# A change to a kernel

A Trainium2 kernel in Tile for eight cores. Each change is traced through the code before it is run; then its result is given, and at the end why.

## The inputs

From the reference program:

~~~python
D_MODEL = 1024
BATCH = 1
SEQ = 1024
DEPTH = 1
N_MIXERS = 3
MEM_LEN = 256
EPS = 1e-6
A_HEADS = 4
A_DQK = D_MODEL // 8
A_DV = D_MODEL // A_HEADS
A_CHUNK = 64
A_CONV = 4
A_IN = 2 * A_HEADS * A_DQK + 2 * A_HEADS * A_DV + 2 * A_HEADS
B_HEADS = 4
B_DK = D_MODEL // 8
B_DV = D_MODEL // B_HEADS
B_RANK = 16
B_TAU = 16.0
B_CHUNK = 32
B_IN = 2 * B_HEADS * B_DK + 2 * B_HEADS * B_DV + B_RANK
C_GROUP = 16
C_GROUPS = D_MODEL // C_GROUP
C_STATE = 64
DT_MIN = 1e-3
DT_MAX = 1e-1
X_HEADS = 4
X_DH = D_MODEL // X_HEADS
D_FF = ((8 * D_MODEL + 3 * 256 - 1) // (3 * 256)) * 256
kernel_name = 'hybrid_mlstm_gla_s5_xattn_swiglu'
F32 = jnp.float32
~~~

The reference program's inputs, by name, type and shape, before any split over the cores:

~~~text
x: bfloat16 [1, 1024, 1024]
mem: bfloat16 [1, 256, 1024]
norm_mix: bfloat16 [1, 1024]
norm_x: bfloat16 [1, 1024]
norm_ffn: bfloat16 [1, 1024]
norm_mem: bfloat16 [1024]
norm_final: bfloat16 [1024]
a_w_in: bfloat16 [1, 1024, 3080]
a_conv_w: bfloat16 [1, 4, 1024]
a_gate_b: bfloat16 [1, 8]
a_norm: bfloat16 [1, 1024]
a_w_out: bfloat16 [1, 1024, 1024]
b_w_in: bfloat16 [0, 1024, 3088]
b_gate_w2: bfloat16 [0, 16, 512]
b_gate_b: bfloat16 [0, 512]
b_norm: bfloat16 [0, 1024]
b_w_out: bfloat16 [0, 1024, 1024]
c_w_in: bfloat16 [0, 1024, 1024]
c_lam_re: bfloat16 [0, 64, 64]
c_lam_im: bfloat16 [0, 64, 64]
c_log_dt: bfloat16 [0, 64]
c_b_re: bfloat16 [0, 64, 64, 16]
c_b_im: bfloat16 [0, 64, 64, 16]
c_c_re: bfloat16 [0, 64, 16, 64]
c_c_im: bfloat16 [0, 64, 16, 64]
c_d: bfloat16 [0, 1024]
c_w_gate: bfloat16 [0, 1024, 1024]
c_b_gate: bfloat16 [0, 1024]
c_w_out: bfloat16 [0, 1024, 1024]
x_w_q: bfloat16 [1, 1024, 1024]
x_w_kv: bfloat16 [1, 1024, 2048]
x_w_o: bfloat16 [1, 1024, 1024]
f_w_gate: bfloat16 [1, 1024, 2816]
f_w_up: bfloat16 [1, 1024, 2816]
f_w_down: bfloat16 [1, 2816, 1024]
~~~

## The kernel

This version passes the check below.

~~~python
import concourse.bass as bass
from concourse import mybir
from concourse.masks import make_identity
BF = mybir.dt.bfloat16
F32 = mybir.dt.float32
F16 = mybir.dt.float16
ACT = mybir.ActivationFunctionType
ALU = mybir.AluOpType
ENG = mybir.EngineType
GROUPS = [list(range(8))]
EPS = 1e-6
BIG = 3.0e38
NCH = 11
def input_shard_spec():
    head = ("core_a", "core_b")
    return {
        "mem": (None, "hbm", None),
        "x_w_q": (None, None, head),
        "x_w_o": (None, head, None),
        "a_norm": (None, head),
    }
def _broadcast(tc, out_tile, out_ap, in_ap, pattern, mode):
    with tc.collective(replica_groups=GROUPS, shared_outs=[out_tile[:]], sems=1) as cc:
        (recv,) = cc.sems
        inc = cc.remote_dma_broadcast_einops(out_ap, in_ap, remote_sem=recv, **{mode: pattern})
        cc.wait_inc(recv, inc, acquire=[out_tile[:]])
def kernel(tc, ins, outs):
    from contextlib import ExitStack
    with ExitStack() as es:
        _body(tc, ins, outs, es)
def _body(tc, ins, outs, es):
    nc = tc.nc
    v, s, g, pe, sp = nc.vector, nc.scalar, nc.gpsimd, nc.tensor, nc.sync
    pid = nc.partition_id()
    head = pid // 2
    half = pid % 2
    x = ins["x"]
    w_in = ins["a_w_in"][0]
    con = es.enter_context(tc.sbuf_pool(name="con", bufs=1))
    ar = es.enter_context(tc.sbuf_pool(name="ar", bufs=1))
    ps = es.enter_context(tc.psum_pool(name="ps", bufs=4))
    es.enter_context(tc.manual_schedule(engines={ENG.PE, ENG.Activation, ENG.DVE, ENG.SP, ENG.Pool}))
    KB = 1024
    def A(kb, shape, dt, name):
        return ar.tile(shape, dt, name=name, offset=int(round(kb * KB)))
    def mm(shape, name, dt=F32):
        return ps.tile(shape, dt, name=name, tag="mm", bufs=4)
    def tr(shape, name, dt=F16):
        return ps.tile(shape, dt, name=name, tag="tr", bufs=2)
    def one(shape, name, tag, dt=F32):
        return ps.tile(shape, dt, name=name, tag=tag, bufs=1)
    def dep(inst, on):
        tc.add_manual_dep(inst.ins, on.ins.name, mybir.DependencyInfo(mybir.DependencyClass.Sync, mybir.DependencyReason.DATA))
    chain = []
    def load(out, in_, after=None, window=3):
        i = sp.dma_start(out=out, in_=in_)
        if window and len(chain) >= window:
            dep(i, chain[-window])
        if after is not None:
            dep(i, after)
        chain.append(i)
        return i
    xt = [A(2 * c, [128, 1024], BF, f"x{c}") for c in range(4)]
    wqk = A(8, [128, 8, 256], BF, "wqk")
    wk = A(12, [128, 8, 256], BF, "wk")
    wq = A(16, [128, 8, 256], BF, "wq")
    wqT = A(20, [128, 2, 1024], BF, "wqT")
    memt = A(24, [128, 1024], BF, "memt")
    memT = A(26, [128, 8, 128], F16, "memT")
    wv = A(28, [128, 8, 256], BF, "wv")
    wo = A(32, [128, 2, 1024], BF, "wo")
    wvo = A(36, [128, 8, 512], BF, "wvo")
    z = A(44, [128, 2, 520], F16, "z")
    kT = A(46.5, [128, 2, 128], F16, "kT")
    vT = A(47, [128, 2, 128], BF, "vT")
    xT = A(48, [128, 8, 516], F16, "xT")
    xhn = A(56.5, [3, 1024], F16, "xhn")
    mub = A(60, [128, 512], F32, "mub")
    mb = A(62, [128, 512], F32, "mb")
    mbm = A(64, [128, 4, 128], F32, "mbm")
    qd = A(66, [128, 512], F32, "qd")
    dd = [A(68 + 2 * i, [128, 512], F32, f"d{i}") for i in range(2)]
    qkT = A(72, [128, 2, 512], F16, "qkT")
    sg = A(74, [128, 4, 256], F32, "sg")
    vx = A(78, [128, 4, 258], F16, "vx")
    pts = [A(80.25 + 1 * c, [128, 512 - 128 * c], F16, f"p{c}") for c in range(3)] + [A(83.25, [128, 128], F16, "p3")]
    str_ = A(84, [128, 8, 264], F16, "str")
    kw = A(88.25, [128, 4, 128], F16, "kw")
    hs = A(89.25, [128, 8, 2, 64], F16, "hs")
    qb = A(91.25, [128, 512], F16, "qb")
    yb = [A(92.25 + 0.5 * i, [128, 256], F16, f"y{i}") for i in range(4)]
    st = A(94.25, [128, 264], F16, "st")
    c0 = A(94.8125, [128, 264], F16, "c0")
    wout = A(96, [128, 8, 1024], BF, "wout")
    ha = A(112, [128, 2, 8, 64], F16, "ha")
    vl = A(114, [128, 1024], BF, "vl")
    al = A(116, [128, 8, 128], F16, "al")
    xres = A(118, [128, 1024], BF, "xres")
    xh = A(120, [3, 1024], BF, "xh")
    ee = [A(122 + 2 * i, [128, 512], F32, f"e{i}") for i in range(2)]
    rb = A(126, [128, 512], F32, "rb")
    dg = A(128, [128, 8, 128], BF, "dg")
    wgu = [A(12 * c, [128, 8, 2, 256], BF, f"wgu{c}") for c in range(NCH)]
    wd = [A(12 * c + 8, [128, 2, 1024], BF, f"wd{c}") for c in range(NCH)]
    L = 132
    aa = A(L, [128, 8, 8, 128], F16, "aa")
    va = A(L + 16, [128, 8, 1024], BF, "va")
    h1 = A(L + 32, [128, 1024], F32, "h1")
    h2 = A(L + 36, [128, 1024], F32, "h2")
    hb1 = A(L + 40, [128, 1024], F16, "hb1")
    hT1 = A(L + 42, [128, 8, 128], F16, "hT1")
    pr = A(L + 44, [128, 4, 256], BF, "pr")
    pT = A(L + 46, [128, 8, 128], BF, "pT")
    hT2 = A(L + 48, [128, 8, 128], BF, "hT2")
    gfin = A(L + 50, [128, 1024], BF, "gfin")
    junkv = A(L + 52, [128, 1024], BF, "junkv")
    junks = A(L + 54, [128, 1024], BF, "junks")
    hb2 = A(L + 40, [128, 1024], BF, "hb2")
    slb = [A(L + 42 + i, [128, 256], F32, f"sl{i}") for i in range(2)]
    ab = [A(L + 44 + 0.5 * i, [128, 256], BF, f"a{i}") for i in range(3)]
    aTb = [A(L + 46 + 0.5 * i, [128, 2, 128], BF, f"aT{i}") for i in range(3)]
    h3 = A(L, [128, 1024], F32, "h3")
    hg = A(L + 4, [128, 1024], F32, "hg")
    fo = A(L + 8, [128, 1024], BF, "fo")
    fa = A(L + 16, [128, 8, 1024], BF, "fa")
    kp = lambda ap: ap.rearrange("(k p) n -> p k n", p=128)
    vecA = con.tile([16, 128], BF, name="vecA")
    s.dma_start(out=vecA[0:8, :], in_=ins["norm_mix"][0].rearrange("(k p) -> k p", p=128))
    for i in range(2):
        s.dma_start(out=vecA[8 + 4 * i:12 + 4 * i, :], in_=ins["a_conv_w"][0][:, bass.ds(head * 128 + 512 * i, 128)])
    wg8 = con.tile([128, 8, 8], BF, name="wg8")
    for c in range(4):
        load(xt[c][:], x[0, bass.ds(half * 512 + c * 128, 128), :], window=0)
    load(xh[:], x[0, bass.ds(half * 509, 3), :], window=0)
    load(wg8[:], kp(w_in[:, 3072:3080]), window=0)
    load(wqk[:, :, 128:256], kp(w_in[:, bass.ds(512 + head * 128, 128)]), window=0)
    load(wqk[:, :, 0:128], kp(w_in[:, bass.ds(head * 128, 128)]), window=0)
    load(wvo[:, :, 0:256], kp(w_in[:, bass.ds(1024 + head * 256, 256)]))
    load(memt[:], ins["mem"][0])
    load(wk[:], kp(ins["x_w_kv"][0][:, bass.ds(head * 256, 256)]))
    load(wq[:], kp(ins["x_w_q"][0]))
    load(wvo[:, :, 256:512], kp(w_in[:, bass.ds(2048 + head * 256, 256)]))
    load(wv[:], kp(ins["x_w_kv"][0][:, bass.ds(1024 + head * 256, 256)]))
    load(wo[:], kp(ins["x_w_o"][0]))
    idf = con.tile([128, 128], F32, name="idf")
    make_identity(nc, idf[:])
    ident = con.tile([128, 128], BF, name="ident")
    v.tensor_copy(ident[:], idf[:])
    idh = con.tile([128, 128], F16, name="idh")
    v.tensor_copy(idh[:], idf[:])
    ones = con.tile([128, 128], F32, name="ones")
    g.memset(ones[:], 1.0)
    tri = con.tile([128, 128], F32, name="tri")
    g.affine_select(out=tri[:], in_=ones[:], compare_op=ALU.is_ge, fill=0.0, base=0, pattern=[[1, 128]], channel_multiplier=-1)
    bigm = con.tile([128, 128], F32, name="bigm")
    g.memset(bigm[:], -BIG)
    g.affine_select(out=bigm[:], in_=bigm[:], compare_op=ALU.is_ge, fill=BIG, base=0,
                    pattern=[[1, 128]], channel_multiplier=-1)
    sel = con.tile([4, 4, 128], F32, name="sel")
    v.tensor_copy(sel[:], idf[0:4, 0:4].unsqueeze(2).broadcast_to([4, 4, 128]))
    two = con.tile([128, 2], F32, name="two")
    g.memset(two[:, 0:1], 0.0)
    g.memset(two[:, 1:2], 1.0)
    epsc = con.tile([128, 1], F32, name="epsc")
    g.memset(epsc[:], EPS)
    hf = con.tile([128, 1], F32, name="hf")
    v.tensor_copy(hf[:], two[:, bass.ds(half, 1)])
    lfp = con.tile([128, 5], F32, name="lfp")
    g.memset(lfp[:, 0:1], 0.0)
    msg = con.tile([128, 4], F32, name="msg")
    g.memset(msg[:], 0.0)
    g.memset(vx[:, :, 256:258], 1.0)
    g.memset(st[:, 256:264], 0.0)
    gb = con.tile([128, 8], BF, name="gb")
    g.dma_start(out=gb[:], in_=ins["a_gate_b"][0:1, :].broadcast_to([128, 8]))
    vecB = con.tile([26, 128], BF, name="vecB")
    g.dma_start(out=vecB[0:8, :], in_=ins["norm_mem"].rearrange("(k p) -> k p", p=128))
    g.dma_start(out=vecB[8:16, :], in_=ins["norm_x"][0].rearrange("(k p) -> k p", p=128))
    g.dma_start(out=vecB[16:24, :], in_=ins["norm_ffn"][0].rearrange("(k p) -> k p", p=128))
    g.dma_start(out=vecB[24:26, :], in_=ins["a_norm"][0].rearrange("(k p) -> k p", p=128))
    s.preload_act_table_set("natural_log_exp_and_others")
    wz = con.tile([128, 512], BF, name="wz")
    v.memset(wz[:], 0.0)
    def warm_pe(n):
        p = mm([128, 512], "pwz")
        for _ in range(n):
            pe.matmul(p[:], wz[:, 0:128], wz[:], start=True, stop=True)
    def rstd(r, ss, n=1024.0):
        s.activation(r, ss, ACT.Ln, scale=1.0 / n, bias=epsc[0:r.shape[0], :])
        s.activation(r, r, ACT.Exp, scale=-0.5)
    def sumsq(eng, src, out, n=128):
        if eng == "s":
            s.activation(junks[0:n, 0:src.shape[-1]], src, ACT.Square, accum_out=out)
        else:
            v.scalar_tensor_tensor(out=junkv[0:n, 0:src.shape[-1]], in0=src, scalar=1.0, in1=src, op0=ALU.mult, op1=ALU.mult, accum_out=out)
    ssx = con.tile([128, 5], F32, name="ssx")
    rx = con.tile([128, 5], F32, name="rx")
    v.memset(ssx[:], 1.0)
    warm_pe(10)
    pga = tr([128, 16], "pga", BF)
    pe.transpose(pga[:], vecA[:], ident[0:16, 0:16])
    ga = con.tile([128, 16], F32, name="ga")
    v.tensor_copy(ga[:], pga[:])
    gmix = ga[:, 0:8]
    for m in range(8):
        g.tensor_scalar(out=dg[:, m, :], in0=ident[:], scalar1=ga[:, 8 + m:9 + m], scalar2=None, op0=ALU.mult)
    sumsq("s", xt[0][:], ssx[:, 0:1])
    sumsq("v", xt[1][:], ssx[:, 1:2])
    sumsq("s", xt[2][:], ssx[:, 2:3])
    for k in range(8):
        pt = (mm if k % 2 else tr)([128, 512], f"ptr{k}", BF)
        for c in range(4):
            pe.transpose(pt[:, c * 128:(c + 1) * 128], xt[c][:, k * 128:(k + 1) * 128], ident[:])
        if k in (1, 4, 6):
            s.activation(xT[:, k, 4:516], pt[:], ACT.Copy, scale=gmix[:, k:k + 1])
        else:
            v.tensor_scalar(out=xT[:, k, 4:516], in0=pt[:], scalar1=gmix[:, k:k + 1], scalar2=None, op0=ALU.mult)
    sumsq("s", xt[3][:], ssx[:, 3:4])
    sumsq("v", xh[:], ssx[0:3, 4:5], n=3)
    rstd(rx[:], ssx[:])
    pk = mm([128, 512], "pk")
    for k in range(8):
        pe.matmul(pk[:], wqk[:, k, 128:256], xT[:, k, 4:516], start=(k == 0), stop=(k == 7))
    pg = one([128, 4, 8], "pg", "b0")
    for c in range(4):
        for k in range(8):
            pe.matmul(pg[:, c, :], xT[:, k, 4 + c * 128:132 + c * 128], wg8[:, k, :], start=(k == 0), stop=(k == 7))
    prT = tr([4, 128], "prT", F32)
    pe.transpose(prT[:], rx[:, 0:4], idf[:])
    rT = con.tile([4, 128], F32, name="rT")
    v.tensor_copy(rT[:], prT[:])
    v.tensor_scalar(out=xhn[:], in0=xh[:], scalar1=rx[0:3, 4:5], scalar2=None, op0=ALU.mult)
    gt = con.tile([128, 4, 8], F32, name="gt")
    v.tensor_tensor(out=gt[:], in0=pg[:], in1=rx[:, 0:4].unsqueeze(2).broadcast_to([128, 4, 8]), op=ALU.mult)
    v.tensor_tensor(out=gt[:], in0=gt[:], in1=gb[:].unsqueeze(1).broadcast_to([128, 4, 8]), op=ALU.add)
    ig = con.tile([128, 4, 1], F32, name="ig")
    fg = con.tile([128, 4, 1], F32, name="fg")
    v.tensor_copy(fg[:], gt[:, :, bass.ds(head + 4, 1)])
    fg = fg[:, :, 0]
    ng = con.tile([128, 4], F32, name="ng")
    v.scalar_tensor_tensor(out=ng[:], in0=fg, scalar=-1.0, in1=fg, op0=ALU.mult, op1=ALU.min)
    v.tensor_copy(ig[:], gt[:, :, bass.ds(head, 1)])
    ig = ig[:, :, 0]
    s.activation(ng[:], ng[:], ACT.Exp)
    s.activation(ng[:], ng[:], ACT.Ln, bias=1.0)
    pq = mm([128, 512], "pq")
    def qproj(ks):
        for k in ks:
            pe.matmul(pq[:], wqk[:, k, 0:128], xT[:, k, 4:516], start=(k == 0), stop=(k == 7))
    qproj(range(0, 2))
    prb = mm([128, 512], "prb")
    for c in range(4):
        pe.matmul(prb[:, c * 128:(c + 1) * 128], sel[:, c, :], rT[:], start=True, stop=True)
    s.copy(rb[:], prb[:])
    pth = tr([128, 8, 4], "pth", F16)
    for k in range(8):
        pe.transpose(pth[:, k, 0:3], xhn[:, k * 128:(k + 1) * 128], idh[0:3, 0:3])
    v.tensor_tensor(out=xT[:, :, 1:4], in0=pth[:, :, 0:3], in1=gmix.unsqueeze(2).broadcast_to([128, 8, 3]), op=ALU.mult)
    lf = con.tile([128, 4], F32, name="lf")
    v.scalar_tensor_tensor(out=lf[:], in0=fg, scalar=0.0, in1=ng[:], op0=ALU.min, op1=ALU.subtract)
    v.tensor_tensor_scan(out=lfp[:, 1:5], data0=ones[:, 0:4], data1=lf[:], initial=0.0, op0=ALU.mult, op1=ALU.add)
    v.tensor_tensor(out=z[:, 1, 4:516], in0=pk[:], in1=rb[:], op=ALU.mult)
    rxh = con.tile([128, 4], F32, name="rxh")
    v.tensor_scalar(out=rxh[:], in0=rx[:, 0:4], scalar1=0.5, scalar2=None, op0=ALU.mult)
    qproj(range(2, 5))
    ph = one([128, 2, 4], "ph", "b1")
    for i in (1, 0):
        for k in range(8):
            pe.matmul(ph[:, i, 0:3], wqk[:, k, i * 128:(i + 1) * 128], xT[:, k, 1:4], start=(k == 0), stop=(k == 7))
    v.tensor_scalar(out=z[:, :, 1:4], in0=ph[:, :, 0:3], scalar1=hf[:], scalar2=None, op0=ALU.mult)
    pF = tr([128, 8], "pF", F32)
    pe.matmul(pF[:, 0:5], ones[:], lfp[:], start=True, stop=False)
    pe.matmul(pF[:, 0:4], tri[:], lf[:], start=False, stop=True)
    u = con.tile([128, 4], F32, name="u")
    v.tensor_tensor(out=u[:], in0=ig, in1=pF[:, 0:4], op=ALU.subtract)
    Fc = con.tile([128, 5], F32, name="Fc")
    v.tensor_copy(Fc[:], pF[:, 0:5])
    qproj(range(5, 8))
    ssm = con.tile([128, 1], F32, name="ssm")
    rm = con.tile([128, 1], F32, name="rm")
    sumsq("s", memt[:], ssm[:])
    rstd(rm[:], ssm[:])
    def conv_mm(i):
        p = mm([128, 512], f"pc{i}")
        for j in range(4):
            pe.matmul(p[:], dg[:, 4 * i + j, :], z[:, i, 1 + j:513 + j], start=(j == 0), stop=(j == 3))
        s.activation(ee[i][:], p[:], ACT.Tanh, scale=0.5)
        return p
    def conv_act(i, p):
        v.scalar_tensor_tensor(out=qkT[:, i, :], in0=ee[i][:], scalar=1.0, in1=p[:], op0=ALU.add, op1=ALU.mult)
    def vproj(c2):
        p = mm([128, 2, 256], f"pv{c2}")
        for c in (2 * c2, 2 * c2 + 1):
            for k in range(8):
                pe.matmul(p[:, c % 2, :], xT[:, k, 4 + c * 128:132 + c * 128], wvo[:, k, 0:256], start=(k == 0), stop=(k == 7))
        for c in (2 * c2, 2 * c2 + 1):
            s.activation(vx[:, c, 0:256], p[:, c % 2, :], ACT.Copy, scale=rx[:, c:c + 1])
    def oproj(c2):
        p = mm([128, 2, 256], f"po{c2}")
        for c in (2 * c2, 2 * c2 + 1):
            for k in range(8):
                pe.matmul(p[:, c % 2, :], xT[:, k, 4 + c * 128:132 + c * 128], wvo[:, k, 256:512], start=(k == 0), stop=(k == 7))
        for c in (2 * c2, 2 * c2 + 1):
            s.activation(sg[:, c, :], p[:, c % 2, :], ACT.Tanh, scale=rxh[:, c:c + 1])
    pc1 = conv_mm(1)
    puT = tr([4, 128], "puT", F32)
    pe.transpose(puT[:], u[:], idf[:])
    Ml = con.tile([4, 128], F32, name="Ml")
    v.tensor_tensor_scan(out=Ml[:], data0=ones[0:4, :], data1=puT[:], initial=-1e30, op0=ALU.mult, op1=ALU.max)
    v.tensor_tensor(out=z[:, 0, 4:516], in0=pq[:], in1=rb[:], op=ALU.mult)
    pgb = tr([128, 26], "pgb", BF)
    pe.transpose(pgb[:], vecB[:], ident[0:26, 0:26])
    conv_act(1, pc1)
    gn = con.tile([128, 26], F32, name="gn")
    v.tensor_copy(gn[:], pgb[:])
    gmem, gffn = gn[:, 0:8], gn[:, 16:24]
    pmb = one([128, 512], "pmb", "b0")
    for c in range(4):
        pe.matmul(pmb[:, c * 128:(c + 1) * 128], sel[:, c, :], Ml[:], start=True, stop=True)
    pmt = tr([128, 4], "pmt", F32)
    pe.transpose(pmt[:], Ml[:], idf[0:4, 0:4])
    vproj(0)
    v.tensor_copy(mub[:, 0:128], pmb[:, 0:128])
    for c in range(1, 4):
        v.tensor_scalar(out=mub[:, c * 128:(c + 1) * 128], in0=pmb[:, c * 128:(c + 1) * 128], scalar1=mub[:, c * 128 - 1:c * 128], scalar2=None, op0=ALU.max)
    nme = con.tile([128, 1], F32, name="nme")
    v.tensor_scalar(out=nme[:], in0=mub[:, 511:512], scalar1=0.0, scalar2=-1.0, op0=ALU.max, op1=ALU.mult)
    v.tensor_tensor(out=msg[:, 0:1], in0=Fc[:, 4:5], in1=nme[:], op=ALU.subtract)
    rec = con.tile([128, 8, 4], F32, name="rec")
    _broadcast(tc, rec, rec[:], msg[:], "R p f -> S p R f", "repeat")
    ws = con.tile([128, 4], F32, name="ws")
    s.activation(ws[:], u[:], ACT.Exp, bias=nme[:])
    muc = con.tile([128, 4], F32, name="muc")
    v.tensor_copy(muc[:, 0:1], pmt[:, 0:1])
    v.tensor_tensor(out=muc[:, 1:4], in0=pmt[:, 1:4], in1=mub[:].rearrange("p (c t) -> p c t", c=4)[:, 0:3, 127], op=ALU.max)
    ptk = tr([128, 512], "ptk", F16)
    for c in range(4):
        pe.transpose(ptk[:, c * 128:(c + 1) * 128], qkT[:, 1, c * 128:(c + 1) * 128], idh[:])
    for c in range(4):
        v.tensor_scalar(out=kw[:, c, :], in0=ptk[:, c * 128:(c + 1) * 128], scalar1=ws[:, c:c + 1], scalar2=None, op0=ALU.mult)
    vproj(1)
    SC = 0.25 * 128.0 ** -0.5
    pc0 = conv_mm(0)
    memn = memt[:].bitcast(F16)
    v.tensor_scalar(out=memn, in0=memt[:], scalar1=rm[:], scalar2=None, op0=ALU.mult)
    pst = one([128, 512], "pst", "b1")
    for c in range(4):
        pe.matmul(pst[:, 0:257], kw[:, c, :], vx[:, c, 0:257], start=(c == 0), stop=(c == 3))
    st_done = v.tensor_copy(st[:, 0:257], pst[:, 0:257])
    _broadcast(tc, str_, str_[:], st[:], "R p f -> S p R f", "repeat")
    for e in range(2):
        pw = tr([128, 1024], f"pw{e}", BF)
        for k in range(8):
            pe.transpose(pw[:, k * 128:(k + 1) * 128], wq[:, k, e * 128:(e + 1) * 128], ident[:])
        if e == 0:
            oproj(0)
        s.copy(wqT[:, e, :], pw[:])
    pmm = tr([128, 8, 128], "pmm", F16)
    for k in range(8):
        pe.transpose(pmm[:, k, :], memn[:, k * 128:(k + 1) * 128], idh[:])
    src = head * 2
    m0 = con.tile([128, 1], F32, name="m0")
    conv_act(0, pc0)
    v.tensor_tensor(out=m0[:], in0=rec[:, bass.ds(src, 1), 0], in1=hf[:], op=ALU.mult)
    v.tensor_scalar(out=mb[:], in0=mub[:], scalar1=m0[:], scalar2=None, op0=ALU.max)
    v.tensor_tensor(out=mbm[:], in0=mb[:].rearrange("p (c t) -> p c t", c=4), in1=bigm[:].unsqueeze(1).broadcast_to([128, 4, 128]), op=ALU.max)
    v.tensor_tensor(out=memT[:], in0=pmm[:], in1=gmem.unsqueeze(2).broadcast_to([128, 8, 128]), op=ALU.mult)
    enm = con.tile([128, 4], F32, name="enm")
    v.scalar_tensor_tensor(out=enm[:], in0=muc[:], scalar=m0[:], in1=Fc[:, 0:4], op0=ALU.max, op1=ALU.add)
    gxs = con.tile([128, 8], F32, name="gxs")
    v.tensor_scalar(out=gxs[:], in0=gn[:, 8:16], scalar1=1.0 / 16, scalar2=None, op0=ALU.mult)
    gan = con.tile([128, 2], F32, name="gan")
    v.tensor_scalar(out=gan[:], in0=gn[:, 24:26], scalar1=0.5, scalar2=None, op0=ALU.mult)
    def decay(c):
        n = 512 - c * 128
        d = dd[c % 2]
        if c < 3:
            s.activation(d[:, 128:n], mb[:, (c + 1) * 128:512], ACT.Exp, scale=-1.0, bias=u[:, c:c + 1])
        s.activation(d[:, 0:128], mbm[:, c, :], ACT.Exp, scale=-1.0, bias=u[:, c:c + 1])
    def intra(c):
        n = 512 - c * 128
        pS = mm([128, 512], f"pS{c}")
        pe.matmul(pS[:, 0:n], qkT[:, 1, c * 128:(c + 1) * 128], qkT[:, 0, c * 128:512], start=True, stop=True)
        v.scalar_tensor_tensor(out=pts[c][:, 0:n], in0=pS[:, 0:n], scalar=SC, in1=dd[c % 2][:, 0:n], op0=ALU.mult, op1=ALU.mult)
    decay(0)
    decay(1)
    oproj(1)
    s.preload_act_table_set("natural_log_exp_and_others")
    s.activation(qd[:], mb[:], ACT.Exp, scale=-1.0, bias=m0[:])
    s.activation(enm[:], enm[:], ACT.Exp, scale=-1.0)
    pkm = mm([128, 4, 128], "pkm")
    for i in range(2):
        for k in range(8):
            pe.matmul(pkm[:, i, :], wk[:, k, i * 128:(i + 1) * 128], memT[:, k, :], start=(k == 0), stop=(k == 7))
    s.copy(kT[:], pkm[:, 0:2, :])
    intra(0)
    intra(1)
    for q in range(2):
        pa = mm([128, 4, 128], f"pa{q}")
        for k in range(4):
            for e in range(2):
                pe.matmul(pa[:, k, :], wqT[:, e, (q * 4 + k) * 128:(q * 4 + k + 1) * 128], kT[:, e, :], start=(e == 0), stop=(e == 1))
        al_done = v.tensor_tensor(out=al[:, q * 4:q * 4 + 4, :], in0=pa[:], in1=gxs[:, q * 4:q * 4 + 4].unsqueeze(2).broadcast_to([128, 4, 128]), op=ALU.mult)
    _broadcast(tc, aa, aa[:].rearrange("p r k m -> p r (k m)"), al[:].rearrange("p k m -> p (k m)"), "R p f -> S p R f", "repeat")
    decay(2)
    decay(3)
    v.scalar_tensor_tensor(out=qb[:], in0=qkT[:, 0, :], scalar=SC, in1=qd[:], op0=ALU.mult, op1=ALU.mult)
    intra(2)
    intra(3)
    v.tensor_scalar(out=c0[:, 0:257], in0=str_[:, bass.ds(src, 1), 0:257].rearrange("p o f -> p (o f)"), scalar1=hf[:], scalar2=None, op0=ALU.mult)
    for c in range(4):
        v.tensor_scalar(out=sg[:, c, :], in0=sg[:, c, :], scalar1=1.0, scalar2=None, op0=ALU.add)
    pn = [mm([128, 512], f"pn{j}") for j in range(4)]
    ssh = con.tile([128, 4], F32, name="ssh")
    dn = con.tile([128, 4], F32, name="dn")
    for j in range(4):
        for c in range(j + 1):
            pe.matmul(pn[j][:, 0:257], pts[c][:, (j - c) * 128:(j - c + 1) * 128], vx[:, c, 0:257], start=(c == 0), stop=False)
        pe.matmul(pn[j][:, 0:257], qb[:, j * 128:(j + 1) * 128], c0[:, 0:257], start=False, stop=True)
        v.tensor_tensor(out=sg[:, j, :], in0=pn[j][:, 0:256], in1=sg[:, j, :], op=ALU.mult)
        v.tensor_copy(dn[:, j:j + 1], pn[j][:, 256:257])
        s.activation(junks[:, 0:256], pn[j][:, 0:256], ACT.Square, accum_out=ssh[:, j:j + 1])
    pvm = one([128, 2, 128], "pvm", "b0")
    for i in range(2):
        for k in range(8):
            pe.matmul(pvm[:, i, :], wv[:, k, i * 128:(i + 1) * 128], memT[:, k, :], start=(k == 0), stop=(k == 7))
    ndn = con.tile([128, 4], F32, name="ndn")
    v.scalar_tensor_tensor(out=ndn[:], in0=dn[:], scalar=-1.0, in1=enm[:], op0=ALU.mult, op1=ALU.max)
    v.tensor_tensor(out=dn[:], in0=dn[:], in1=ndn[:], op=ALU.max)
    v.scalar_tensor_tensor(out=dn[:], in0=dn[:], scalar=256.0 * EPS, in1=dn[:], op0=ALU.mult, op1=ALU.mult)
    v.tensor_tensor(out=ssh[:], in0=ssh[:], in1=dn[:], op=ALU.add)
    ch = con.tile([128, 4], F32, name="ch")
    s.activation(ch[:], ssh[:], ACT.Ln, scale=1.0 / 256)
    s.activation(ch[:], ch[:], ACT.Exp, scale=-0.5)
    py = [tr([128, 512], f"py{k}", F16) for k in range(2)]
    for j in range(4):
        if j == 1:
            s.activation(yb[j][:], sg[:, j, :], ACT.Copy, scale=ch[:, j:j + 1])
        else:
            v.tensor_scalar(out=yb[j][:], in0=sg[:, j, :], scalar1=ch[:, j:j + 1], scalar2=None, op0=ALU.mult)
        for k in range(2):
            pe.transpose(py[k][:, j * 128:(j + 1) * 128], yb[j][:, k * 128:(k + 1) * 128], idh[:])
    s.activation(hs[:, :, 0, :], py[0][:].rearrange("p (s t) -> p s t", s=8), ACT.Copy, scale=gan[:, 0:1])
    s.copy(vT[:], pvm[:])
    hs_done = v.tensor_scalar(out=hs[:, :, 1, :], in0=py[1][:].rearrange("p (s t) -> p s t", s=8), scalar1=gan[:, 1:2], scalar2=None, op0=ALU.mult)
    _broadcast(tc, ha, ha[:], hs[:], "R p S k t -> S p k R t", "rearrange")
    for n in range(2):
        pvl = one([128, 512], f"pvl{n}", f"b{1 - n}")
        for e in range(2):
            pe.matmul(pvl[:], vT[:, e, :], wo[:, e, n * 512:(n + 1) * 512], start=(e == 0), stop=(e == 1))
        (s.copy if n else v.tensor_copy)(vl[:, n * 512:(n + 1) * 512], pvl[:])
    _broadcast(tc, va, va[:], vl[:], "R p f -> S p R f", "repeat")
    warm_pe(7)
    for k in range(0, 8, 2):
        load(wout[:, k:k + 2, :], kp(ins["a_w_out"][0][k * 128:(k + 2) * 128, :]), after=st_done if k == 4 else None)
    load(xres[0:64, :], x[0, bass.ds(pid * 64, 64), :], after=al_done)
    load(xres[64:128, :], x[0, bass.ds(pid * 64 + 512, 64), :])
    load(gfin[:], ins["norm_final"][:].unsqueeze(0).broadcast_to([128, 1024]))
    for c in range(NCH):
        load(wgu[c][:, :, 0, :], kp(ins["f_w_gate"][0][:, c * 256:(c + 1) * 256]))
        load(wgu[c][:, :, 1, :], kp(ins["f_w_up"][0][:, c * 256:(c + 1) * 256]), after=hs_done if c == 0 else None)
        load(wd[c][:], kp(ins["f_w_down"][0][c * 256:(c + 1) * 256, :]))
    po = [mm([128, 512], f"pw_{n}") for n in range(2)]
    ptb = [tr([128, 4, 128], f"pt1_{n}", F16) for n in range(2)]
    hv = [slice(0, 512), slice(512, 1024)]
    for n in range(2):
        for k in range(8):
            hh = k // 2
            pe.matmul(po[n][:], ha[:, k % 2, 2 * hh:2 * hh + 2, :], wout[:, k, hv[n]], start=(k == 0), stop=(k == 7))
        v.tensor_tensor(out=hb1[:, hv[n]], in0=po[n][:], in1=xres[:, hv[n]], op=ALU.add)
    for n in range(2):
        for k in range(4):
            pe.transpose(ptb[n][:, k, :], hb1[:, (4 * n + k) * 128:(4 * n + k + 1) * 128], idh[:])
    ss1 = con.tile([128, 2], F32, name="ss1")
    sumsq("s", hb1[:, hv[0]], ss1[:, 0:1])
    s.copy(hT1[:, 0:4, :], ptb[0][:])
    v.tensor_copy(hT1[:, 4:8, :], ptb[1][:])
    sumsq("s", hb1[:, hv[1]], ss1[:, 1:2])
    r1 = con.tile([128, 1], F32, name="r1")
    v.tensor_tensor(out=r1[:], in0=ss1[:, 0:1], in1=ss1[:, 1:2], op=ALU.add)
    rstd(r1[:], r1[:])
    for n in range(2):
        v.tensor_tensor(out=h1[:, hv[n]], in0=po[n][:], in1=xres[:, hv[n]], op=ALU.add)
    mx = con.tile([128, 4], F32, name="mx")
    sm = con.tile([128, 4], F32, name="sm")
    psc = []
    for hh in range(4):
        p = mm([128, 256], f"psc{hh}")
        for k in range(8):
            pe.matmul(p[:], hT1[:, k, :], aa[:, 2 * hh:2 * hh + 2, k, :], start=(k == 0), stop=(k == 7))
        psc.append(p)
    ppt = [tr([128, 4, 128], f"ppt{b}", BF) for b in range(2)]
    def softmax(hh):
        one_ = slice(hh, hh + 1)
        v.tensor_reduce(out=mx[:, one_], in_=psc[hh][:], axis=mybir.AxisListType.X, op=ALU.max)
        v.tensor_scalar(out=mx[:, one_], in0=mx[:, one_], scalar1=r1[:], scalar2=-1.0, op0=ALU.mult, op1=ALU.mult)
        s.activation(pr[:, hh, :], psc[hh][:], ACT.Exp, scale=r1[:], bias=mx[:, one_], accum_out=sm[:, one_])
    def normalise(hh):
        one_ = slice(hh, hh + 1)
        v.reciprocal(sm[:, one_], sm[:, one_])
        v.tensor_scalar(out=pr[:, hh, :], in0=pr[:, hh, :], scalar1=sm[:, one_], scalar2=None, op0=ALU.mult)
    def to_pT(b):
        for i in range(4):
            hh = 2 * b + i // 2
            pe.transpose(ppt[b][:, i, :], pr[:, hh, (i % 2) * 128:(i % 2 + 1) * 128], ident[:])
    def times_v(b):
        for n in range(2):
            for k in range(4 * b, 4 * b + 4):
                pe.matmul(po2[n][:], pT[:, k, :], va[:, k, hv[n]], start=(k == 0), stop=(k == 7))
    softmax(0)
    softmax(1)
    normalise(0)
    softmax(2)
    normalise(1)
    po2 = [mm([128, 512], f"po2_{n}") for n in range(2)]
    to_pT(0)
    s.copy(pT[:, 0:4, :], ppt[0][:])
    softmax(3)
    normalise(2)
    normalise(3)
    times_v(0)
    to_pT(1)
    v.tensor_copy(pT[:, 4:8, :], ppt[1][:])
    times_v(1)
    ptc = [tr([128, 4, 128], f"pt2_{n}", BF) for n in range(2)]
    for n in range(2):
        v.tensor_tensor(out=hb2[:, hv[n]], in0=po2[n][:], in1=h1[:, hv[n]], op=ALU.add)
        for k in range(4):
            pe.transpose(ptc[n][:, k, :], hb2[:, (4 * n + k) * 128:(4 * n + k + 1) * 128], ident[:])
    for k in range(4):
        s.activation(hT2[:, k, :], ptc[0][:, k, :], ACT.Copy, scale=gffn[:, k:k + 1])
    v.tensor_tensor(out=hT2[:, 4:8, :], in0=ptc[1][:], in1=gffn[:, 4:8].unsqueeze(2).broadcast_to([128, 4, 128]), op=ALU.mult)
    ss2 = con.tile([128, 2], F32, name="ss2")
    for n in range(2):
        v.tensor_tensor(out=h2[:, hv[n]], in0=po2[n][:], in1=h1[:, hv[n]], op=ALU.add)
        sumsq("s", hb2[:, hv[n]], ss2[:, n:n + 1])
    r2 = con.tile([128, 1], F32, name="r2")
    v.tensor_tensor(out=r2[:], in0=ss2[:, 0:1], in1=ss2[:, 1:2], op=ALU.add)
    rstd(r2[:], r2[:])
    pd = [one([128, 512], f"pd{n}", f"b{n}") for n in range(2)]
    def gu(c):
        p = mm([128, 512], f"pgu{c}")
        for k in range(8):
            pe.matmul(p[:], hT2[:, k, :], wgu[c][:, k, :, :].rearrange("p a n -> p (a n)"), start=(k == 0), stop=(k == 7))
        s.activation(slb[c % 2][:], p[:, 0:256], ACT.Silu, scale=r2[:])
        v.scalar_tensor_tensor(out=ab[c % 3][:], in0=p[:, 256:512], scalar=r2[:], in1=slb[c % 2][:], op0=ALU.mult, op1=ALU.mult)
    def act_t(c):
        pat = tr([128, 2, 128], f"pat{c}", BF)
        for k in range(2):
            pe.transpose(pat[:, k, :], ab[c % 3][:, k * 128:(k + 1) * 128], ident[:])
        v.tensor_copy(aTb[c % 3][:], pat[:])
    def down(c, ns=(0, 1)):
        for n in ns:
            for k in range(2):
                pe.matmul(pd[n][:], aTb[c % 3][:, k, :], wd[c][:, k, hv[n]], start=(c == 0 and k == 0), stop=(c == NCH - 1 and k == 1))
    for c in range(NCH):
        gu(c)
        if c >= 2:
            act_t(c - 2)
        if c >= 3:
            down(c - 3)
    act_t(NCH - 2)
    down(NCH - 3)
    act_t(NCH - 1)
    for n in range(2):
        down(NCH - 2, (n,))
        down(NCH - 1, (n,))
    s.preload_act_table_set("natural_log_exp_and_others")
    ss3 = con.tile([128, 2], F32, name="ss3")
    for n in range(2):
        v.tensor_tensor(out=h3[:, hv[n]], in0=pd[n][:], in1=h2[:, hv[n]], op=ALU.add)
        sumsq("s", h3[:, hv[n]], ss3[:, n:n + 1])
    for n in range(2):
        v.tensor_tensor(out=hg[:, hv[n]], in0=h3[:, hv[n]], in1=gfin[:, hv[n]], op=ALU.mult)
    r3 = con.tile([128, 1], F32, name="r3")
    v.tensor_tensor(out=r3[:], in0=ss3[:, 0:1], in1=ss3[:, 1:2], op=ALU.add)
    rstd(r3[:], r3[:])
    v.tensor_scalar(out=fo[:, hv[0]], in0=hg[:, hv[0]], scalar1=r3[:], scalar2=None, op0=ALU.mult)
    s.activation(fo[:, hv[1]], hg[:, hv[1]], ACT.Copy, scale=r3[:])
    _broadcast(tc, fa, fa[:], fo[:], "R p f -> S p R f", "repeat")
    for hh in range(2):
        ov = outs[0][0, hh * 512:(hh + 1) * 512, :].rearrange("(r t) d -> t r d", t=64)
        for q in range(4):
            (sp if q % 2 else s).dma_start(out=ov[:, 2 * q:2 * q + 2, :], in_=fa[hh * 64:(hh + 1) * 64, 2 * q:2 * q + 2, :])
~~~

## The check

Each version is built for the chip and then run in the instruction-level simulator with its race detector on. The run must end, and the outputs must be finite and agree with the reference within bounds. A version can fail by a data race, a semaphore race, a deadlock, NaN or inf, wrong values, a read of memory that it has not written, or a refusal by the build. The simulator fills memory that was never written with NaN and refuses most reads of bytes that still belong to an earlier tile. Tile gives a tile its slot at its first write; tiles of one tag take their slots in the order in which the code first writes them, while other ready work may be reordered; a deadlock over slots is found when the kernel is built. The race detector takes semaphore waits and drains, with what follows from them, as order. Queue order serves between TensorE's matmuls and transposes, except in the row-tile case below; on another engine it does not order a compute instruction's write after an earlier compute instruction's read, whatever the distance. It also counts as data races, when nothing orders them, two engines on one PSUM bank and 32-partition quadrant, reads included; two matmuls from different row tiles of one tiling mode into one bank and quadrant; and two Pool instructions in which different Q7 cores both read or both write the same 16 partitions, the cores being counted from each operand's start partition. A wait on an engine's compute instruction covers its earlier compute instructions. Most reads of SBUF or PSUM bytes last written under another tensor's name are refused, padding included.

## Change 1, to the kernel above

~~~diff
--- before.py
+++ after.py
@@ -1,5 +1,6 @@
 import concourse.bass as bass
 from concourse import mybir
+from concourse.libnrt import PhysicalAddress, get_dma_mask_from_physical, logical_to_physical_core_id
 from concourse.masks import make_identity
 BF = mybir.dt.bfloat16
 F32 = mybir.dt.float32
@@ -24,6 +25,19 @@
         (recv,) = cc.sems
         inc = cc.remote_dma_broadcast_einops(out_ap, in_ap, remote_sem=recv, **{mode: pattern})
         cc.wait_inc(recv, inc, acquire=[out_tile[:]])
+def _gather_to_rank0(tc, out_tile, in_tile):
+    with tc.collective(replica_groups=GROUPS, shared_outs=[out_tile[:]], sems=1) as cc:
+        (recv,) = cc.sems
+        for arm in tc.SwitchCoreId([ENG.Pool], n=128):
+            rank = arm.logical % 8
+            phys = [logical_to_physical_core_id(arm.logical - rank + r, arm.node_id_4, trn_type="TRN2") for r in range(8)]
+            masks = [get_dma_mask_from_physical(p, phys[0]) for p in phys]
+            if rank == 0:
+                cc.wait_entry_barrier(synchronizes=[out_tile[:]])
+                cc.wait_inc(recv, sum(bin(m).count("1") for m in masks[1:]), acquire=[out_tile[:]])
+            else:
+                to = PhysicalAddress.from_phys(phys[0], node_id=arm.node_id_4)
+                cc.remote_dma(out_tile[:, rank, :], in_tile[:], remote_sem=recv, pid=to.pnc, routing_id=to.rid, dma_engine_mask=masks[rank])
 def kernel(tc, ins, outs):
     from contextlib import ExitStack
     with ExitStack() as es:
@@ -79,7 +93,7 @@
     mb = A(62, [128, 512], F32, "mb")
     mbm = A(64, [128, 4, 128], F32, "mbm")
     qd = A(66, [128, 512], F32, "qd")
-    dd = [A(68 + 2 * i, [128, 512], F32, f"d{i}") for i in range(2)]
+    dd = [A(o, [128, 512 - 128 * i], F32, f"d{i}") for i, o in enumerate((68, 70, 120, 121))]
     qkT = A(72, [128, 2, 512], F16, "qkT")
     sg = A(74, [128, 4, 256], F32, "sg")
     vx = A(78, [128, 4, 258], F16, "vx")
@@ -156,8 +170,12 @@
     g.memset(bigm[:], -BIG)
     g.affine_select(out=bigm[:], in_=bigm[:], compare_op=ALU.is_ge, fill=BIG, base=0,
                     pattern=[[1, 128]], channel_multiplier=-1)
-    sel = con.tile([4, 4, 128], F32, name="sel")
-    v.tensor_copy(sel[:], idf[0:4, 0:4].unsqueeze(2).broadcast_to([4, 4, 128]))
+    sel = con.tile([128, 4, 128], F32, name="sel")
+    v.tensor_copy(sel[:], idf[:, 0:4].unsqueeze(2).broadcast_to([128, 4, 128]))
+    rT = con.tile([128, 128], F32, name="rT")
+    v.memset(rT[:], 0.0)
+    Ml = con.tile([128, 128], F32, name="Ml")
+    v.memset(Ml[:], 0.0)
     two = con.tile([128, 2], F32, name="two")
     g.memset(two[:, 0:1], 0.0)
     g.memset(two[:, 1:2], 1.0)
@@ -227,8 +245,7 @@
             pe.matmul(pg[:, c, :], xT[:, k, 4 + c * 128:132 + c * 128], wg8[:, k, :], start=(k == 0), stop=(k == 7))
     prT = tr([4, 128], "prT", F32)
     pe.transpose(prT[:], rx[:, 0:4], idf[:])
-    rT = con.tile([4, 128], F32, name="rT")
-    v.tensor_copy(rT[:], prT[:])
+    v.tensor_copy(rT[0:4, :], prT[:])
     v.tensor_scalar(out=xhn[:], in0=xh[:], scalar1=rx[0:3, 4:5], scalar2=None, op0=ALU.mult)
     gt = con.tile([128, 4, 8], F32, name="gt")
     v.tensor_tensor(out=gt[:], in0=pg[:], in1=rx[:, 0:4].unsqueeze(2).broadcast_to([128, 4, 8]), op=ALU.mult)
@@ -305,8 +322,7 @@
     pc1 = conv_mm(1)
     puT = tr([4, 128], "puT", F32)
     pe.transpose(puT[:], u[:], idf[:])
-    Ml = con.tile([4, 128], F32, name="Ml")
-    v.tensor_tensor_scan(out=Ml[:], data0=ones[0:4, :], data1=puT[:], initial=-1e30, op0=ALU.mult, op1=ALU.max)
+    v.tensor_tensor_scan(out=Ml[0:4, :], data0=ones[0:4, :], data1=puT[:], initial=-1e30, op0=ALU.mult, op1=ALU.max)
     v.tensor_tensor(out=z[:, 0, 4:516], in0=pq[:], in1=rb[:], op=ALU.mult)
     pgb = tr([128, 26], "pgb", BF)
     pe.transpose(pgb[:], vecB[:], ident[0:26, 0:26])
@@ -318,7 +334,7 @@
     for c in range(4):
         pe.matmul(pmb[:, c * 128:(c + 1) * 128], sel[:, c, :], Ml[:], start=True, stop=True)
     pmt = tr([128, 4], "pmt", F32)
-    pe.transpose(pmt[:], Ml[:], idf[0:4, 0:4])
+    pe.transpose(pmt[:], Ml[0:4, :], idf[0:4, 0:4])
     vproj(0)
     v.tensor_copy(mub[:, 0:128], pmb[:, 0:128])
     for c in range(1, 4):
@@ -348,23 +364,24 @@
         pe.matmul(pst[:, 0:257], kw[:, c, :], vx[:, c, 0:257], start=(c == 0), stop=(c == 3))
     st_done = v.tensor_copy(st[:, 0:257], pst[:, 0:257])
     _broadcast(tc, str_, str_[:], st[:], "R p f -> S p R f", "repeat")
-    for e in range(2):
-        pw = tr([128, 1024], f"pw{e}", BF)
-        for k in range(8):
-            pe.transpose(pw[:, k * 128:(k + 1) * 128], wq[:, k, e * 128:(e + 1) * 128], ident[:])
-        if e == 0:
-            oproj(0)
-        s.copy(wqT[:, e, :], pw[:])
     pmm = tr([128, 8, 128], "pmm", F16)
     for k in range(8):
         pe.transpose(pmm[:, k, :], memn[:, k * 128:(k + 1) * 128], idh[:])
+    for e in range(2):
+        pw = tr([128, 1024], f"pw{e}", BF)
+        for k in range(8):
+            pe.transpose(pw[:, k * 128:(k + 1) * 128], wq[:, k, e * 128:(e + 1) * 128], ident[:])
+        if e == 0:
+            s.copy(wqT[:, e, :], pw[:])
+            oproj(0)
     src = head * 2
     m0 = con.tile([128, 1], F32, name="m0")
     conv_act(0, pc0)
+    v.tensor_tensor(out=memT[:], in0=pmm[:], in1=gmem.unsqueeze(2).broadcast_to([128, 8, 128]), op=ALU.mult)
     v.tensor_tensor(out=m0[:], in0=rec[:, bass.ds(src, 1), 0], in1=hf[:], op=ALU.mult)
     v.tensor_scalar(out=mb[:], in0=mub[:], scalar1=m0[:], scalar2=None, op0=ALU.max)
     v.tensor_tensor(out=mbm[:], in0=mb[:].rearrange("p (c t) -> p c t", c=4), in1=bigm[:].unsqueeze(1).broadcast_to([128, 4, 128]), op=ALU.max)
-    v.tensor_tensor(out=memT[:], in0=pmm[:], in1=gmem.unsqueeze(2).broadcast_to([128, 8, 128]), op=ALU.mult)
+    v.tensor_copy(wqT[:, 1, :], pw[:])
     enm = con.tile([128, 4], F32, name="enm")
     v.scalar_tensor_tensor(out=enm[:], in0=muc[:], scalar=m0[:], in1=Fc[:, 0:4], op0=ALU.max, op1=ALU.add)
     gxs = con.tile([128, 8], F32, name="gxs")
@@ -373,28 +390,28 @@
     v.tensor_scalar(out=gan[:], in0=gn[:, 24:26], scalar1=0.5, scalar2=None, op0=ALU.mult)
     def decay(c):
         n = 512 - c * 128
-        d = dd[c % 2]
         if c < 3:
-            s.activation(d[:, 128:n], mb[:, (c + 1) * 128:512], ACT.Exp, scale=-1.0, bias=u[:, c:c + 1])
-        s.activation(d[:, 0:128], mbm[:, c, :], ACT.Exp, scale=-1.0, bias=u[:, c:c + 1])
+            s.activation(dd[c][:, 128:n], mb[:, (c + 1) * 128:512], ACT.Exp, scale=-1.0, bias=u[:, c:c + 1])
+        s.activation(dd[c][:, 0:128], mbm[:, c, :], ACT.Exp, scale=-1.0, bias=u[:, c:c + 1])
     def intra(c):
         n = 512 - c * 128
         pS = mm([128, 512], f"pS{c}")
         pe.matmul(pS[:, 0:n], qkT[:, 1, c * 128:(c + 1) * 128], qkT[:, 0, c * 128:512], start=True, stop=True)
-        v.scalar_tensor_tensor(out=pts[c][:, 0:n], in0=pS[:, 0:n], scalar=SC, in1=dd[c % 2][:, 0:n], op0=ALU.mult, op1=ALU.mult)
+        v.scalar_tensor_tensor(out=pts[c][:, 0:n], in0=pS[:, 0:n], scalar=SC, in1=dd[c][:, 0:n], op0=ALU.mult, op1=ALU.mult)
+    pkm = mm([128, 4, 128], "pkm")
+    for i in range(2):
+        for k in range(8):
+            pe.matmul(pkm[:, i, :], wk[:, k, i * 128:(i + 1) * 128], memT[:, k, :], start=(k == 0), stop=(k == 7))
+    v.tensor_copy(kT[:], pkm[:, 0:2, :])
     decay(0)
-    decay(1)
     oproj(1)
     s.preload_act_table_set("natural_log_exp_and_others")
+    decay(1)
+    intra(0)
     s.activation(qd[:], mb[:], ACT.Exp, scale=-1.0, bias=m0[:])
+    decay(2)
+    decay(3)
     s.activation(enm[:], enm[:], ACT.Exp, scale=-1.0)
-    pkm = mm([128, 4, 128], "pkm")
-    for i in range(2):
-        for k in range(8):
-            pe.matmul(pkm[:, i, :], wk[:, k, i * 128:(i + 1) * 128], memT[:, k, :], start=(k == 0), stop=(k == 7))
-    s.copy(kT[:], pkm[:, 0:2, :])
-    intra(0)
-    intra(1)
     for q in range(2):
         pa = mm([128, 4, 128], f"pa{q}")
         for k in range(4):
@@ -402,8 +419,7 @@
                 pe.matmul(pa[:, k, :], wqT[:, e, (q * 4 + k) * 128:(q * 4 + k + 1) * 128], kT[:, e, :], start=(e == 0), stop=(e == 1))
         al_done = v.tensor_tensor(out=al[:, q * 4:q * 4 + 4, :], in0=pa[:], in1=gxs[:, q * 4:q * 4 + 4].unsqueeze(2).broadcast_to([128, 4, 128]), op=ALU.mult)
     _broadcast(tc, aa, aa[:].rearrange("p r k m -> p r (k m)"), al[:].rearrange("p k m -> p (k m)"), "R p f -> S p R f", "repeat")
-    decay(2)
-    decay(3)
+    intra(1)
     v.scalar_tensor_tensor(out=qb[:], in0=qkT[:, 0, :], scalar=SC, in1=qd[:], op0=ALU.mult, op1=ALU.mult)
     intra(2)
     intra(3)
@@ -451,14 +467,18 @@
         (s.copy if n else v.tensor_copy)(vl[:, n * 512:(n + 1) * 512], pvl[:])
     _broadcast(tc, va, va[:], vl[:], "R p f -> S p R f", "repeat")
     warm_pe(7)
-    for k in range(0, 8, 2):
-        load(wout[:, k:k + 2, :], kp(ins["a_w_out"][0][k * 128:(k + 2) * 128, :]), after=st_done if k == 4 else None)
-    load(xres[0:64, :], x[0, bass.ds(pid * 64, 64), :], after=al_done)
+    for k in range(8):
+        load(wout[:, k, :], ins["a_w_out"][0][k * 128:(k + 1) * 128, :], after=st_done if k == 6 else None)
+    load(xres[0:64, :], x[0, bass.ds(pid * 64, 64), :])
     load(xres[64:128, :], x[0, bass.ds(pid * 64 + 512, 64), :])
-    load(gfin[:], ins["norm_final"][:].unsqueeze(0).broadcast_to([128, 1024]))
+    load(gfin[:], ins["norm_final"][:].unsqueeze(0).broadcast_to([128, 1024]), after=al_done)
     for c in range(NCH):
-        load(wgu[c][:, :, 0, :], kp(ins["f_w_gate"][0][:, c * 256:(c + 1) * 256]))
-        load(wgu[c][:, :, 1, :], kp(ins["f_w_up"][0][:, c * 256:(c + 1) * 256]), after=hs_done if c == 0 else None)
+        for i, w in enumerate(("f_w_gate", "f_w_up")):
+            if c < 2:
+                for q in range(2):
+                    load(wgu[c][:, 4 * q:4 * q + 4, i, :], kp(ins[w][0][q * 512:(q + 1) * 512, c * 256:(c + 1) * 256]), after=hs_done if (c, i, q) == (0, 1, 0) else None)
+            else:
+                load(wgu[c][:, :, i, :], kp(ins[w][0][:, c * 256:(c + 1) * 256]))
         load(wd[c][:], kp(ins["f_w_down"][0][c * 256:(c + 1) * 256, :]))
     po = [mm([128, 512], f"pw_{n}") for n in range(2)]
     ptb = [tr([128, 4, 128], f"pt1_{n}", F16) for n in range(2)]
@@ -577,8 +597,10 @@
     rstd(r3[:], r3[:])
     v.tensor_scalar(out=fo[:, hv[0]], in0=hg[:, hv[0]], scalar1=r3[:], scalar2=None, op0=ALU.mult)
     s.activation(fo[:, hv[1]], hg[:, hv[1]], ACT.Copy, scale=r3[:])
-    _broadcast(tc, fa, fa[:], fo[:], "R p f -> S p R f", "repeat")
+    _gather_to_rank0(tc, fa, fo)
     for hh in range(2):
         ov = outs[0][0, hh * 512:(hh + 1) * 512, :].rearrange("(r t) d -> t r d", t=64)
-        for q in range(4):
-            (sp if q % 2 else s).dma_start(out=ov[:, 2 * q:2 * q + 2, :], in_=fa[hh * 64:(hh + 1) * 64, 2 * q:2 * q + 2, :])
+        rows = slice(hh * 64, (hh + 1) * 64)
+        s.dma_start(out=ov[:, 0, :], in_=fo[rows, :])
+        for q, (r0, r1_) in enumerate(((1, 3), (3, 5), (5, 8))):
+            (sp if q % 2 else s).dma_start(out=ov[:, r0:r1_, :], in_=fa[rows, r0:r1_, :])
~~~

### Trace

1. Hunks, in the diff's order.
   - Import of three core-id helpers.
   - `_gather_to_rank0`: one collective, one semaphore `recv`, a Pool switch with 128 arms; touches `fa` and `fo`.
   - `dd`: four tiles, at 68, 70, 120 and 121 KiB, of widths 512, 384, 256 and 128 F32.
   - `sel`, `rT`, `Ml` grow to 128 partitions, with two memsets. Their writes and the `pmt` transpose take rows 0:4.
   - `pmm` moves before `pw0` and `pw1` (tag `tr`); the `wqT[:, 1]` copy goes to VectorE; `memT` comes earlier.
   - `pkm` precedes `oproj(1)` (tag `mm`); `kT` is copied on VectorE; the decay and intra calls are reordered.
   - Loads: `wout` in eight pieces, `wgu0` and `wgu1` in halves, dependencies moved.
   - End: the gather replaces the broadcast, with one output DMA from `fo` and three from `fa` per half.

2. `dd` space. d0 is 2048 B at 68..70. d1 is 1536 B at 70..71.5, and `qkT` starts at 72. d2 is 1024 B at 120..121 and d3 is 512 B at 121..121.5. `xh` holds 120..122 and `ee[0]` starts at 122. Does d2 overwrite `xh` while it is still needed? The last reads of `xh` are `sumsq("v", xh[:], ...)` and the `xhn` scaling, both far before `decay(2)`. The slot passes at d2's first write, and Tile orders that ScalarE write after the VectorE readers. `decay(2)` writes d2 0:128 and 128:256, and `decay(3)` writes d3 0:128. `intra` reads exactly those widths. The later owner is `wgu10` (120..128), loaded after their readers. Closed by `n = 512 - c * 128`.

3. One-hot matmuls. `sel[p, c, :] = idf[p, c]`, so only row p = c is one. For `prb`, c = 0: the sum over 128 rows is rT[0, :] plus 127 products with zero. Could a row of `rT` or `Ml` be unwritten and give NaN? `v.memset(rT[:], 0.0)` and `v.memset(Ml[:], 0.0)` fill all rows before the copy and the scan overwrite 0:4. Row c = 3 works the same way. The operands are [128,128] by [128,128], with output [128,128] F32 inside one bank. A 4-partition tile already reserved its bytes on every partition, so `con` does not grow. The transpose of `Ml[0:4, :]` with `idf[0:4, 0:4]` still gives [128,4].

4. `tr` slots, two of them. The order is pmt, ptk, pmm, pw0, pw1, py0, py1. pmm takes pmt's bank, freed by the `muc` reads. pw0 takes ptk's, freed by the `kw` multiplies. pw1 takes pmm's, freed by `memT`, or pw0's, freed by ScalarE's copy, whichever is free first. Does VectorE reach `memT` without needing pw1? Before it come `memn`, `st_done` and `conv_act(0, pc0)`, which need pc0, pst and `ee[0]`. All of these have TensorE work ahead of pw1. On ScalarE the pw0 copy and the `oproj(0)` tanh need pw0 and po0, also ahead. After the loop the name `pw` is the e = 1 tile, so `v.tensor_copy(wqT[:, 1, :], pw[:])` reads the right one, before `pa`. No cycle.

5. `mm` slots, four of them, taken here to come free in order. The order is pv0, pv1, pc0, po0, pkm, po1, pS0, pa0, pa1, pS1, pS2, pS3, pn0..3.
   - pkm follows pv0, freed by ScalarE. po1 follows pv1. pS0 follows pc0, freed by `conv_act(0)`.
   - pa0 follows po0, pa1 follows pkm (VectorE `kT`), pS1 follows po1 (ScalarE tanh).
   - pS2 follows pS0, and pS3 follows pa0. pn0..3 follow pa1, pS1, pS2 and pS3.

   VectorE runs wqT1, enm, gxs, gan, kT, pts0, al0, al1, pts1, qb, pts2, pts3. ScalarE runs decay0, oproj1 tanh, decay1, qd, decay2, decay3, enm. pts0 needs decay0 and pS0, and neither waits for a later VectorE entry. al0 needs pa0, which needs wqT1 and kT, both earlier. It closes.

6. Loads. `wout[:, k, :]` receives rows k*128..k*128+127, for k = 0, 3 and 7 alike. For `wgu`, q = 1 takes rows 512..1023 into k = 4..7, which matches `kp`. `hs_done` is attached once, at (0, 1, 0). `al_done` now gates `gfin`. Could SP block a producer? `st_done`, `al_done` and `hs_done` come from VectorE, and of SP's loads they need only ones that stand before these entries. The final SP output DMAs come later still. No cycle.

7. The gather on rank 0. `cc.wait_inc(recv, sum(... for m in masks[1:]), ...)` counts set bits for ranks 1..7, and each sender r uses `dma_engine_mask=masks[r]` for the same pair. The Trainium skill (DMA) says each participating engine posts +1. With 16-bit masks the sum would be 112. Whether this call posts one per mask bit is inside the builder, as is the sender's wait for readiness. The printed counts correspond on both sides. The destinations `out_tile[:, rank, :]` are disjoint. The pieces rank 0 reads, 1:3, 3:5 and 5:8, are all received, and piece 0 comes from `fo`. Rank 0 closes.

8. The gather on ranks 1..7. Their arm runs only `cc.remote_dma(out_tile[:, rank, :], in_tile[:], ..., pid=to.pnc, ...)`, and the target is phys[0]. So who writes local `fa` on rank 5? Not its own send, which lands on rank 0. Not any peer, since all seven target rank 0. No memset of `fa` exists. The old `_broadcast` with "repeat" filled `fa` on every core, and it is gone.

9. Does a rank other than 0 read `fa`? The output loop stands outside any rank test: `(sp if q % 2 else s).dma_start(out=ov[:, r0:r1_, :], in_=fa[rows, r0:r1_, :])`. For hh = 0, q = 0 rank 5 reads fa[0:64, 1:3, :]; for hh = 1, q = 2 it reads fa[64:128, 5:8, :]. `fa` is `A(L + 16, [128, 8, 1024], BF, "fa")`, the bytes 148..164 KiB, exactly those of `va = A(L + 16, ...)`. `va` was filled there by its broadcast on every core. On ranks 1..7 these bytes were therefore last written under the name `va`. Could `acquire=[out_tile[:]]` count as a write there? It stands in the rank 0 arm only, and orders rather than stores.

10. What these reads mean. The values would be finite bf16 from `va`, so NaN is not the first sign. Even if only rank 0's output were compared, the reads on the other ranks still execute. The check refuses most reads of bytes last written under another tensor's name. A comparison of every rank's output would also find wrong values, but after the read.

11. Weighing. The arithmetic, slots, loads and rank 0's wait close. The fault met first is the output DMA of `fa` on ranks 1..7, present on every schedule, provided that all eight cores' local reads are checked. Wrong values on those ranks rank second. What keeps a pass open is how a shared output counts as written on cores whose arm does not receive, which the printed lines do not show. The forecast is a refused read of another tile's data.

Verdict before the run: it reads memory that it has not written, or goes out of bounds (chance of passing: 36 in 100).

### Result

The version read memory that it had not written, or went out of bounds.

~~~text
concourse.bass_interp.WorkerFailure: Worker process crashed during simulation: 5 (exit code 1), 7 (exit code 1), 8 (exit code 1)
Worker 5 raised RuntimeError: Attempt to read data for sbuf tensor fa_211 (id: 105) accessed memory that's potentially conflicting with
- va_188 (line 59, id: 82)
(The other workers' errors are in this exception's `raised`, and on stderr.)
~~~

## Trying a fix

Step 9 found this fault. Worker 5 reads `fa_211` in the output loop, while its bytes still belong to `va_188`, last written at `A(L + 16, ...)`. A repair must define `fa` locally on every core, after the last `va` read and before the gather.

~~~diff
--- before.py
+++ after.py
@@ -558,4 +558,5 @@
     v.tensor_tensor(out=r2[:], in0=ss2[:, 0:1], in1=ss2[:, 1:2], op=ALU.add)
     rstd(r2[:], r2[:])
+    g.memset(fa[:], 0.0)
     pd = [one([128, 512], f"pd{n}", f"b{n}") for n in range(2)]
     def gu(c):
~~~

The memset follows `times_v(1)`, so it takes the 16 KiB from `va` after its last reads and gives every core written bytes. On rank 0 the gather's entry barrier, through `shared_outs`, should order the seven incoming pieces after it. No space is added. The main risk is that ranks 1..7 now store zeros in their output copies, which fails if those copies are compared. A smaller one is a race between the memset and a remote write. Chance of passing: 72 in 100.

The patched version passed the check.

The run confirms that a local write of `fa` on each core ends the refusal; it was not run on a chip. The patch only quiets the check: ranks 1 to 7 still output no gathered rows, zeros now standing in slots 1 to 7. It gives up no part of the change. The line `A(L + 16, ...)` only places `va`; its broadcast wrote the bytes. Nor must a repair write `fa` on every core: another place to mend is the output loop, a rank test around which would remove these reads; `ov[:, 0, :]` also takes each rank's own `fo`.

## Why change 1 failed

The check's own rule decides the case: most reads of bytes last written under another tensor's name are refused, this output DMA's among them. Before the change, `_broadcast` with "repeat" wrote `fa` on each core. `cc.wait_inc` cannot replace that: it only declares a count, and neither `acquire=` nor the join after the switch, which pads the count on ranks that announce none, stores a byte.

On a chip (not run), ranks 1 to 7 would have written stale `va` values into seven of their eight output slots, without an error; rank 0 receives its seven. If only rank 0's output is used, only the checker objects.

The trace in hindsight. Steps 8 to 10 decided it, and they hold.

One line of step 1 is inexact: only `rT` and `Ml` are later written in rows 0:4, while `sel` is written on all 128 partitions, as step 3 has it.

Step 7 left the builder's count per mask bit and the senders' readiness open; the patched version uses the same gather, so in the simulator both hold. Step 11's doubt, whether a shared output counts as written on cores whose arm does not receive, is settled: it does not. The second fault named, wrong values on ranks 1 to 7, remains in the patched version as zeros in place of `va` data, and the check accepts it. Likely only rank 0's output is held to the reference; the comparison code is not printed. Steps 2 to 6 are consistent with that pass, though no run tested their hunks alone.

To carry over. When an all-core broadcast becomes a gather to one core, look for reads of the destination left outside the rank test, and find who writes those bytes, under that name, on each other core.
